# Half-width experts in the MoE pair loop: gate product on stacked hi/lo rows, with folding moved ahead of the SiLU

A Trainium2 kernel in raw Bass, reviewed for correctness before it was run.

## The reference

~~~python
import math
import jax, jax.numpy as jnp
from jax import lax
import numpy as np
D_MODEL = 1024
BATCH = 1
SEQ = 256
DEPTH = 2
PLE_DIM = 256
N_MIXERS = 2
N_EVEN = (DEPTH + 1) // 2
N_ODD = DEPTH // 2
DH = 64
N_HEADS = D_MODEL // (2 * DH)
QK_WIDTH = N_HEADS * 2 * DH
V_WIDTH = N_HEADS * 2 * DH
QKV_WIDTH = 2 * QK_WIDTH + V_WIDTH
ATTN_SCALE = 1.0 / math.sqrt(DH)
ROPE_THETA = 10000.0
Q_BLOCK = 128
POOL_WINDOWS = (2, 4, 8, 16)
N_GROUPS = len(POOL_WINDOWS)
GROUP_W = D_MODEL // N_GROUPS
D_FF = 2816
N_EXPERTS = 8
TOP_K = 2
D_FF_EXPERT = 3584
RMS_EPS = 1e-6
kernel_name = "hybrid_diffattn_pool_moe_ple"
def rms_norm(x, g, eps=RMS_EPS):
    xf = x.astype(jnp.float32)
    y = xf * lax.rsqrt(jnp.mean(xf * xf, axis=-1, keepdims=True) + eps)
    return (y * g.astype(jnp.float32)).astype(x.dtype)
def rope_tables(seq, dim):
    inv = 1.0 / (ROPE_THETA ** (jnp.arange(0, dim, 2, dtype=jnp.float32) / dim))
    ang = jnp.arange(seq, dtype=jnp.float32)[:, None] * inv[None, :]
    return jnp.cos(ang), jnp.sin(ang)
def apply_rope(x, cos, sin):
    c = cos[None, :, None, None, :].astype(x.dtype)
    s = sin[None, :, None, None, :].astype(x.dtype)
    x1, x2 = jnp.split(x, 2, axis=-1)
    return jnp.concatenate([x1 * c - x2 * s, x2 * c + x1 * s], axis=-1)
def diff_attention(xn, w_qkv, w_o, q_norm, k_norm, lq1, lk1, lq2, lk2, subln_g, lam_init):
    B, S, _ = xn.shape
    qkv = xn @ w_qkv
    q, k, v = jnp.split(qkv, [QK_WIDTH, 2 * QK_WIDTH], axis=-1)
    q = q.reshape(B, S, N_HEADS, 2, DH)
    k = k.reshape(B, S, N_HEADS, 2, DH)
    v = v.reshape(B, S, N_HEADS, 2 * DH)
    cos, sin = rope_tables(S, DH)
    q = apply_rope(rms_norm(q, q_norm), cos, sin)
    k = apply_rope(rms_norm(k, k_norm), cos, sin)
    lam = (jnp.exp(jnp.sum(lq1.astype(jnp.float32) * lk1.astype(jnp.float32)))
           - jnp.exp(jnp.sum(lq2.astype(jnp.float32) * lk2.astype(jnp.float32)))
           + lam_init)
    outs = []
    for blk in range(S // Q_BLOCK):
        q0 = blk * Q_BLOCK
        q1 = q0 + Q_BLOCK
        qb = q[:, q0:q1]
        kb = k[:, :q1]
        vb = v[:, :q1]
        s = jnp.einsum('bqhcd,bkhcd->bhcqk', qb, kb).astype(jnp.float32) * ATTN_SCALE
        mask = jnp.arange(q1)[None, :] <= jnp.arange(q0, q1)[:, None]
        s = jnp.where(mask, s, -jnp.inf)
        a = jax.nn.softmax(s, axis=-1)
        a = a[:, :, 0] - lam * a[:, :, 1]
        outs.append(jnp.einsum('bhqk,bkhe->bqhe', a.astype(vb.dtype), vb))
    o = jnp.concatenate(outs, axis=1)
    o = rms_norm(o, subln_g) * (1.0 - lam_init)
    return o.reshape(B, S, V_WIDTH) @ w_o
def pool_mixer(xn, w_pool, b_pool, scale):
    B, S, D = xn.shape
    xg = xn.reshape(B, S, N_GROUPS, GROUP_W).astype(jnp.float32)
    csum = jnp.cumsum(xg, axis=1)
    t = jnp.arange(S)
    outs = []
    for g, w in enumerate(POOL_WINDOWS):
        cg = csum[:, :, g]
        prev = jnp.pad(cg, ((0, 0), (w, 0), (0, 0)))[:, :S]
        cnt = jnp.minimum(t + 1, w).astype(jnp.float32)[None, :, None]
        outs.append((cg - prev) / cnt - xg[:, :, g])
    y = jnp.stack(outs, axis=2).astype(xn.dtype)
    y = jnp.einsum('bsgc,gce->bsge', y, w_pool) + b_pool
    return y.reshape(B, S, D) * scale
def swiglu(xn, w_gate, w_up, w_down):
    return (jax.nn.silu(xn @ w_gate) * (xn @ w_up)) @ w_down
def moe_swiglu(xn, w_router, w_gate, w_up, w_down):
    logits = (xn @ w_router).astype(jnp.float32)
    top_v, top_i = lax.top_k(logits, TOP_K)
    top_w = jax.nn.softmax(top_v, axis=-1)
    gates = jnp.sum(jax.nn.one_hot(top_i, N_EXPERTS, dtype=jnp.float32) * top_w[..., None], axis=-2)
    out = jnp.zeros_like(xn)
    for e in range(N_EXPERTS):
        ye = swiglu(xn, w_gate[e], w_up[e], w_down[e])
        out = out + gates[..., e:e + 1].astype(xn.dtype) * ye
    return out
def setup_inputs(seed: int = 0) -> dict:
    key = jax.random.key(seed)
    ks = iter(jax.random.split(key, 40))
    f32 = jnp.float32
    def w(shape, fan_in):
        return jax.random.normal(next(ks), shape, f32) * (fan_in ** -0.5)
    def gain(shape):
        return 1.0 + 0.02 * jax.random.normal(next(ks), shape, f32)
    return {
        "x": jax.random.normal(next(ks), (BATCH, SEQ, D_MODEL), f32),
        "p": jax.random.normal(next(ks), (DEPTH, BATCH, SEQ, PLE_DIM), f32),
        "norm_mix": gain((DEPTH, D_MODEL)),
        "norm_ffn": gain((DEPTH, D_MODEL)),
        "norm_ple": gain((DEPTH, D_MODEL)),
        "attn_w_qkv": w((N_EVEN, D_MODEL, QKV_WIDTH), D_MODEL),
        "attn_w_o": w((N_EVEN, V_WIDTH, D_MODEL), V_WIDTH),
        "attn_q_norm": gain((N_EVEN, DH)),
        "attn_k_norm": gain((N_EVEN, DH)),
        "attn_lambda_q1": 0.1 * jax.random.normal(next(ks), (N_EVEN, DH), f32),
        "attn_lambda_k1": 0.1 * jax.random.normal(next(ks), (N_EVEN, DH), f32),
        "attn_lambda_q2": 0.1 * jax.random.normal(next(ks), (N_EVEN, DH), f32),
        "attn_lambda_k2": 0.1 * jax.random.normal(next(ks), (N_EVEN, DH), f32),
        "attn_subln": gain((N_EVEN, 2 * DH)),
        "pool_w": w((N_ODD, N_GROUPS, GROUP_W, GROUP_W), GROUP_W),
        "pool_b": 0.02 * jax.random.normal(next(ks), (N_ODD, N_GROUPS, GROUP_W), f32),
        "pool_scale": 1.0 + 0.1 * jax.random.normal(next(ks), (N_ODD, D_MODEL), f32),
        "ffn_w_gate": w((N_EVEN, D_MODEL, D_FF), D_MODEL),
        "ffn_w_up": w((N_EVEN, D_MODEL, D_FF), D_MODEL),
        "ffn_w_down": w((N_EVEN, D_FF, D_MODEL), D_FF),
        "moe_router": w((N_ODD, D_MODEL, N_EXPERTS), D_MODEL),
        "moe_w_gate": w((N_ODD, N_EXPERTS, D_MODEL, D_FF_EXPERT), D_MODEL),
        "moe_w_up": w((N_ODD, N_EXPERTS, D_MODEL, D_FF_EXPERT), D_MODEL),
        "moe_w_down": w((N_ODD, N_EXPERTS, D_FF_EXPERT, D_MODEL), D_FF_EXPERT),
        "ple_w_proj": w((DEPTH, PLE_DIM, D_MODEL), PLE_DIM),
        "ple_w_gate": w((DEPTH, D_MODEL, D_MODEL), D_MODEL),
    }
def reference(x, p, norm_mix, norm_ffn, norm_ple,
              attn_w_qkv, attn_w_o, attn_q_norm, attn_k_norm,
              attn_lambda_q1, attn_lambda_k1, attn_lambda_q2, attn_lambda_k2, attn_subln,
              pool_w, pool_b, pool_scale,
              ffn_w_gate, ffn_w_up, ffn_w_down,
              moe_router, moe_w_gate, moe_w_up, moe_w_down,
              ple_w_proj, ple_w_gate):
    h = x
    for i in range(DEPTH):
        j = i // 2
        xn = rms_norm(h, norm_mix[i])
        if i % N_MIXERS == 0:
            lam_init = 0.8 - 0.6 * math.exp(-0.3 * i)
            mix = diff_attention(xn, attn_w_qkv[j], attn_w_o[j], attn_q_norm[j], attn_k_norm[j],
                                 attn_lambda_q1[j], attn_lambda_k1[j],
                                 attn_lambda_q2[j], attn_lambda_k2[j], attn_subln[j], lam_init)
        else:
            mix = pool_mixer(xn, pool_w[j], pool_b[j], pool_scale[j])
        h = h + mix
        xn = rms_norm(h, norm_ffn[i])
        if i % 2 == 0:
            ff = swiglu(xn, ffn_w_gate[j], ffn_w_up[j], ffn_w_down[j])
        else:
            ff = moe_swiglu(xn, moe_router[j], moe_w_gate[j], moe_w_up[j], moe_w_down[j])
        h = h + ff
        gate = jax.nn.sigmoid(rms_norm(h, norm_ple[i]) @ ple_w_gate[i])
        h = h + gate * (p[i].astype(h.dtype) @ ple_w_proj[i])
    return h
_drawn_inputs = setup_inputs
def setup_inputs(seed=0):
    import zlib
    import numpy as np
    out = dict(_drawn_inputs(seed))
    spreads = {}
    factors = {'norm_ple': 200.0,
     'attn_q_norm': 2.793,
     'attn_lambda_q1': 2.957,
     'attn_lambda_k1': 6.682,
     'attn_subln': 3.013,
     'pool_b': 19.354,
     'norm_ffn': 3.566,
     'attn_lambda_k2': 3.128,
     'pool_scale': 3.483}
    for name, (base, spread) in spreads.items():
        noise = np.random.default_rng([zlib.crc32(name.encode()), seed]).standard_normal(out[name].shape)
        drawn = base * np.exp(spread * noise) if base else spread * noise
        out[name] = __import__('jax').numpy.asarray(drawn.astype(out[name].dtype))
    for name, factor in factors.items():
        out[name] = (out[name] * factor).astype(out[name].dtype)
    return out
~~~

## The kernel before

This version passed the check below.

Parts that the change does not touch are left out, as marked.

~~~python
from contextlib import ExitStack
import concourse.bass as bass
from concourse import mybir
F32 = mybir.dt.float32
BF16 = mybir.dt.bfloat16
F32R = mybir.dt.float32r
I32 = mybir.dt.int32
U32 = mybir.dt.uint32
ALU = mybir.AluOpType
ACT = mybir.ActivationFunctionType
AX_X = mybir.AxisListType.X
P = 128
SEQ = 256
TT = SEQ // P
D = 1024
KD = D // P
DH = 64
HEADS = D // (2 * DH)
SUB = 2 * HEADS
NE = 8
FF = 2816
FE = 3584
PLE = 256
EPS = 1e-6
LAM_INIT = 0.2
SCALE = DH ** -0.5
MASKED = -1e30
UNIT = 2048
RAW = 7
SPLIT = 3
AHEAD = 2
U_QKV = 0
U_WO = 12
U_PROJ = 16
U_FFN = U_PROJ + 1
JF = FF // 256
U_PLE0 = U_FFN + 3 * JF
U_POOL = U_PLE0 + 5
U_MOE = U_POOL + 1
FB = FE // 512
PER_EXPERT = 6 * FB
U_TURN = U_MOE + PER_EXPERT - 2
EXTRA = 2
U_WIDE = U_TURN - RAW - EXTRA
SLOTS = P
FEW = SLOTS // 2
ROOM = (SLOTS, FEW, SLOTS, FEW, SLOTS, FEW, SLOTS, SLOTS)
SECOND = ((7, FEW), (1, FEW), (0, SLOTS), (3, FEW), (2, SLOTS), (5, FEW), (4, SLOTS), (0, SEQ), (6, SLOTS), (0, SEQ), (0, SEQ))
RANK_AT = (0, 5, 1, 6, 2, 7, 3, 4)
PLACES = NE + len(SECOND)
EXTRA_TURNS = 10
U_PAIR = U_TURN - 2 + 2 * PER_EXPERT
U_TAIL = U_PAIR + 2 + PER_EXPERT
DEEP = SPLIT + 1
def trunk(nc, dram):
    ctx = ExitStack()
    with ctx:
        def sb(name, shape, dt=F32):
            return ctx.enter_context(nc.sbuf_tensor(name, shape, dt))
        def sem(name):
            return ctx.enter_context(nc.semaphore(name))
# ... lines 62 to 68 left out
        with nc.sbuf_tensor("wide", [P, 6144], F32) as wide:
            pass
        with nc.sbuf_tensor("extra_raw", [P, EXTRA * UNIT], F32) as extra_raw:
# ... lines 72 to 74 left out
        with nc.sbuf_tensor("qk_scratch", [P, D], F32) as qk_scratch:
# ... lines 76 to 78 left out
        with nc.sbuf_tensor("k_pad", [P, HEADS, 2, SEQ], F32) as k_pad:
# ... lines 80 to 95 left out
        with nc.sbuf_tensor("rope_g", [P, 2, TT, 4, DH // 2], F32) as rope_g:
# ... lines 97 to 130 left out
        with nc.sbuf_tensor("o_scratch", [P, 512], F32) as o_scratch:
# ... lines 132 to 135 left out
        ps = ctx.enter_context(nc.psum_tensor("ps", [P, 8, 512], F32))
        qkv = wide[:, :].rearrange("p (t n) -> p t n", t=TT)
        q_t = xs[:, :, :].rearrange("p t n -> p (t n)").rearrange("p (h s) -> p h s", h=HEADS)
        gain_bc = [wide[:, 0:D], wide[:, D:2 * D]]
        scale_bc = wide[:, 2 * D:3 * D]
        bias_bc = wide[:, 3 * D:4 * D]
        band_hi = xe[:, 0:D].rearrange("p (g s) -> p g s", g=4)
        band_own = xe[:, D:2 * D].rearrange("p (g s) -> p g s", g=4)
        xe_parts, xb_parts = (x[:, :].rearrange("p (c h s) -> p c h s", c=KD, h=2) for x in (xe, xb))
        few_t = p_t_hi[:, 0, :]
        few_hidden = few_t.rearrange("p (c h s) -> p c h s", c=4, h=2)
        picks_t = p_t_lo[:, 0, :]
        Y_BANKS = (6, 3)
        sort_cols = tmp[:, 1024:1024 + 8 * NE]
        sort_key, sort_rank, sort_count, sort_over = (sort_cols[:, n * NE:(n + 1) * NE] for n in range(4))
        sort_order = tmp[:, 1024 + 4 * NE:1024 + 4 * NE + PLACES]
        sort_own = tmp[:, 1088:1088 + PLACES * NE].rearrange("p (a e) -> p a e", a=PLACES)
        sort_work = tmp[:, 1280:1280 + TT * PLACES * NE].rearrange("p (t a e) -> p t a e", t=TT, a=PLACES)
        iota_next = tmp[:, 1664:1664 + SLOTS]
        band_lo = pick_t[:, 0:64].rearrange("p (g s) -> p g s", g=4)
        early = wide[:, 4 * D:5 * D]
        p_sb = qkv[:, :, 2 * D:2 * D + 512].rearrange("p l (t n) -> p l t n", t=TT)
# ... lines 158 to 177 left out
        (hi_ready, lo_ready, unit_used,
         x_landed0, x_landed1, gain_row_landed, gain_turned, gain_col_ready, half_landed, half_hi, half_lo, p_landed, gain_landed0, gain_landed1, small_landed, scale_landed, bias_landed, consts_ready, rows_split_hi, rows_split_lo, gain_cols_landed, xs_gained, router_gained, mixed, y_half,
         dve_chain, pool_chain, tile0_used, counts_inverted, bands_ready, mixer_scaled,
         p_transposed, p_hi_ready, p_lo_ready,
         squares_ready, mean_ready, rstd_ready, xs_ready, xs_transposed, xt_hi_ready, xt_lo_ready,
         resid_ready, block_copied,
         rope_g_ready, qk_squares, qk_mean, qk_rstd, qk_rotated, q_transposed, k_transposed, q_copied, k_top_copied, k_bottom_copied, k_zeroed,
         lam_summed, lam_exp, lam_ready,
         scores_ready, shift_ready, exp_ready, probs_ready, probs_transposed, probs_t_copied,
         av_ready, av_copied,
         o_squares, o_mean, o_rstd, o_normed, o_transposed, o_hi_ready, o_lo_ready, wo_ready,
         early_ready, early_copied, silu_ready, hidden_ready, hidden_transposed, ht_hi_ready, ht_lo_ready, sig_ready, projected,
         biased, pooled, pool_hi, pool_lo,
         gate_copied, up_copied, gate_summed, up_summed, router_hi_ready, router_lo_ready, routed, logits_t_ready, logits_ready, gap_ready, gap_exp, mask_ready, counted, more_ready,
         rows_hi, rows_lo,
         pick_ready, gathered, xe_hi_ready, xe_lo_ready, pick_transposed, pick_t_copied,
         y_hi_ready, y_lo_ready, scattered, added, stored) = (sem(n) for n in """
         hi_ready lo_ready unit_used
         x_landed0 x_landed1 gain_row_landed gain_turned gain_col_ready half_landed half_hi half_lo p_landed gain_landed0 gain_landed1 small_landed scale_landed bias_landed consts_ready rows_split_hi rows_split_lo gain_cols_landed xs_gained router_gained mixed y_half
         dve_chain pool_chain tile0_used counts_inverted bands_ready mixer_scaled
         p_transposed p_hi_ready p_lo_ready
         squares_ready mean_ready rstd_ready xs_ready xs_transposed xt_hi_ready xt_lo_ready
         resid_ready block_copied
         rope_g_ready qk_squares qk_mean qk_rstd qk_rotated q_transposed k_transposed q_copied k_top_copied k_bottom_copied k_zeroed
         lam_summed lam_exp lam_ready
         scores_ready shift_ready exp_ready probs_ready probs_transposed probs_t_copied
         av_ready av_copied
         o_squares o_mean o_rstd o_normed o_transposed o_hi_ready o_lo_ready wo_ready
         early_ready early_copied silu_ready hidden_ready hidden_transposed ht_hi_ready ht_lo_ready sig_ready projected
         biased pooled pool_hi pool_lo
         gate_copied up_copied gate_summed up_summed router_hi_ready router_lo_ready routed logits_t_ready logits_ready gap_ready gap_exp mask_ready counted more_ready
         rows_hi rows_lo
         pick_ready gathered xe_hi_ready xe_lo_ready pick_transposed pick_t_copied
         y_hi_ready y_lo_ready scattered added stored""".split())
        gain_landed = [gain_landed0, gain_landed1]
        x_landed = [x_landed0, x_landed1]
        def in_wide(u):
            return U_WIDE <= u < U_WIDE + EXTRA
        def ring(u):
            return u if u < U_WIDE else u - EXTRA
        COLUMNS = (2, 3, 4, 5)
# ... lines 219 to 243 left out
        def split_hi(u, k=0, by=None):
# ... lines 245 to 251 left out
            if by is not None:
# ... lines 253 to 260 left out
                return
            nc.scalar.activation(hi, raw_slot(u), ACT.Copy).then_inc(hi_ready, 1)
        def split_lo(u, k=0, by=None):
            nc.vector.wait_ge(hi_ready, u + 1 + rounds(u, k))
# ... lines 265 to 277 left out
            nc.vector.tensor_tensor(lo, raw_slot(u), hi.bitcast(F32),
                                    ALU.subtract).then_inc(lo_ready, 1)
        def split_wait(eng, u, k=0):
            eng.wait_ge(lo_ready, u + 1 + rounds(u, k))
# ... lines 282 to 450 left out
        XT_OF = {0: 0, 1: 1, 2: 2, 4: 3, 5: 4}
        NORM_BANKS = {n: (5, 6, 3, 4) if n == 5 else (4, 5, 6, 7) for n in XT_OF}
        FREE_BANK = {1: 2, 4: 3}
        PROJ_BANKS = ((0, 1, 2, 3), (0, 1, 2, 7))
        GATE_BANKS = ((4, 5, 6, 7), (5, 6, 3, 4))
        BUFS = 3
        GRANULES = {9: 4, 10: 2, 11: 1, 12: 1, 13: 1, 14: 1, 15: 1, 16: 1, 17: 1}
        DEFERRED = (2, 4, 5)
        BY_TILE, BY_HALF = ((0, 0), (0, 1), (1, 0), (1, 1)), ((0, 0), (1, 0), (0, 1), (1, 1))
        QUARTERS = {0: BY_TILE, 1: BY_TILE, 2: BY_TILE, 3: BY_HALF, 4: BY_TILE, 5: BY_HALF}
        TURNED = {0: BY_TILE, 1: BY_TILE, 2: BY_HALF, 4: BY_HALF, 5: BY_HALF}
        XS_AT = {0: 0, 1: 4, 4: 8, 5: 12}
# ... lines 463 to 465 left out
        PIECE_BANKS = (5, 2, 5, 2)
        PAIR_BLOCKS = [(f, e) for f in range(FB) for e in range(2)]
        SCATTERS = {(0, 1, 1): (-1, 0), (0, 1, 3): (-1, 1), (0, 1, 5): (-1, 2), (1, 0, 1): (-1, 3),
                    (1, 0, 5): (0, 0), (1, 1, 1): (0, 1), (1, 1, 3): (0, 2), (1, 1, 5): (0, 3)}
        LAST_SCATTERS = {(1, 1): (-1, 0), (1, 3): (-1, 1), (1, 5): (-1, 2), (2, 1): (-1, 3),
# ... lines 471 to 491 left out
        HEAD_TILES = TT * HEADS
# ... lines 493 to 507 left out
        O_BANKS = (6, 3, 4, 5)
        @block.tensor
        def _(pe):
# ... lines 511 to 751 left out
            transpose_o(3)
            wo_second(1, 0)
            wo_second(0, 1)
            unit(U_WO + 3)
            for c in range(4):
                if c == 3:
                    transpose_norm(1, (0, 1), warm=False)
                last = product(ps[:, 3, :], acts(4 + c, 1), weights(U_WO + 3, c, 0, 512, 512), False, c == 3)
            last.then_inc(unit_used, 1)
            def hidden_rows(n):
                return hidden.rearrange("q (h p c) -> q h p c", h=2, c=2)[:, n // 2, :, n % 2]
            def transpose_hidden(g, k=0, few=False):
                pe.wait_ge(hidden_ready, g + 1 + FB * k)
                pe.wait_ge(ht_lo_ready, g + FB * k)
                for n in range(4):
                    if few:
                        last = nc.tensor.matmul(ps[:, 2, n * FEW:(n + 1) * FEW], hidden_rows(n), fold[:, :],
                                                start=True, stop=True)
                        continue
                    last = nc.tensor.transpose(ps[:, 2, n * P:(n + 1) * P], hidden_rows(n), ident[:, :])
                last.then_inc(hidden_transposed, 1)
            def dense_in(j):
                for n, freed in ((0, gate_summed), (1, up_summed)):
                    u = dense_group(j) + n
                    unit(u)
                    if j:
                        pe.wait_ge(freed, j)
                    for half in range(2):
                        for c in range(KD):
# ... lines 781 to 790 left out
            def dense_out(j):
                u = dense_down(j)
                unit(u)
                pe.wait_ge(ht_lo_ready, j + 1)
                for tt in range(TT):
                    for half in range(2):
# ... lines 797 to 800 left out
                    if j == JF - 1 and tt == 0:
                        last.then_inc(tile0_used, 1)
                last.then_inc(unit_used, 2 if j == JF - 1 else 1)
            pe.wait_ge(resid_ready, 2)
            pe.wait_ge(p_lo_ready, 2)
            unit(U_PROJ)
            for half in range(2):
                for c in range(2):
                    last = project_part(0, 0, half, c, U_PROJ)
                last.then_inc(unit_used if half else early_ready, 1)
            pe.wait_ge(resid_ready, 4)
            keep_clock(2, 16)
            transpose_norm(1, (2, 3))
            pe.wait_ge(early_copied, 2)
            for j in range(JF):
                dense_in(j)
# ... lines 817 to 819 left out
            unit(U_PLE0)
            pe.wait_ge(up_summed, JF)
            project(0, 1, U_PLE0)
            dense_out(JF - 1)
            transpose_norm(2, (0, 1, 2))
            gates(0, U_PLE0 + 1)
            pe.wait_ge(sig_ready, 3)
            keep_clock(4, 60)
            pe.wait_ge(bands_ready, 1)
            pe.wait_ge(sig_ready, 4)
            for c in range(KD):
                g, bank, first = c // 2, c, slice(c * P, (c + 1) * P)
                if c % 4 == 0:
                    pe.wait_ge(rows_lo, 1 + c // 4)
                if c == 2:
                    pe.wait_ge(projected, 4)
                nc.tensor.matmul(ps[:, bank, 0:SEQ], a_hi[:, first], band_hi[:, g, :], start=True, stop=False)
                nc.tensor.matmul(ps[:, bank, 0:SEQ], a_lo[:, first], band_hi[:, g, :], start=False, stop=False)
# ... lines 838 to 897 left out
            def gather_piece(i, k, ht_done):
# ... lines 899 to 904 left out
                if i == 1:
                    pe.wait_ge(ht_lo_ready, ht_done)
                if i > 1:
                    pe.wait_ge(xe_lo_ready, at + i - 1)
# ... lines 909 to 925 left out
            def product_few(out, x, w, first, last):
                nc.tensor.matmul(out, x, w[0], start=first, stop=False)
                return nc.tensor.matmul(out, x, w[1], start=False, stop=last)
            def down(u, f, half, g, t, k=0, end=False, h_t=(h_t_hi, h_t_lo), few=False):
                unit(u, k)
                pe.wait_ge(ht_lo_ready, g + 1 + FB * k)
                for n in range(2):
                    for c in range(2):
# ... lines 934 to 940 left out
                    if end and n == 0:
                        last.then_inc(y_half, 1)
                last.then_inc(unit_used, 1)
            def gate_or_up(u, n, half, x, g, k=0, few=False):
                unit(u, k)
                if half == 0:
                    pe.wait_ge((silu_ready, hidden_ready)[n], g + FB * k)
                for c in range(4):
                    d, w = 4 * half + c, weights(u, c, 0, 512, 512)
                    if few and n == 1:
                        both = x[:, 2 * d * P + FEW:2 * d * P + FEW + P]
                        last = product_few(ps[:, n, :], both, w, d == 0, d == KD - 1)
                    else:
                        rows = x[:, 2 * d * P:(2 * d + 1) * P], x[:, (2 * d + 1) * P:(2 * d + 2) * P]
                        last = product(ps[:, n, :], rows, w, d == 0, d == KD - 1)
                last.then_inc(unit_used, 1)
            def transpose_picks(k, experts):
                pe.wait_ge(added, 4 + 4 * k)
                for e in range(experts):
# ... lines 960 to 988 left out
            def pair(k, first=False):
                for f, e in PAIR_BLOCKS:
# ... lines 991 to 994 left out
                        if (f, e, at) in SCATTERS:
                            t, q = SCATTERS[f, e, at]
                            if not (first and t < 0):
                                scatter(q, t, k)
                    for n in range(2):
                        for half in range(2):
                            if f == 0 and e == 0 and n == 0:
                                pe.wait_ge(xe_lo_ready, 2 * half + 4 + 2 * k)
                            gate_or_up(u + 2 * n + half, n, half, x, g, k, few)
                            if n == 0 and half == 1:
                                if f == 0 and e == 0:
                                    pe.wait_ge(xe_lo_ready, 6 + 2 * k)
                                transpose_hidden(g - 1, k, few=e == 1)
                            if f == 3 and e == 0 and n == 1 and half == 0:
                                transpose_picks(k, 2)
                            if f == FB - 1 and e == 1 and n == 1:
                                gather_piece(half, k + 2, g + FB * k)
                            between(2 * n + half)
                    if bare:
                        continue
                    if f == 1:
                        if e or not first:
# ... lines 1017 to 1098 left out
        def _(act):
            def used(u, k=0):
                act.wait_ge(unit_used, u + 1 + rounds(u, k))
            scratch = [tmp[:, 512:1024], tmp[:, 1024:1536], tmp[:, 1536:2048], xe[:, 0:512]]
# ... lines 1103 to 1133 left out
            FIRST = ((0, 0), (1, 0), (0, 1), (1, 1))
# ... lines 1135 to 1195 left out
            def copy_av(m):
                act.wait_ge(av_ready, 4 * (m + 1))
                nc.scalar.activation(o_of(m), ps[:, 7, :], ACT.Copy).then_inc(av_copied, 1)
            def square_o(m):
                act.wait_ge(av_copied, m + 1)
# ... lines 1201 to 1207 left out
            for u in range(6):
# ... lines 1209 to 1216 left out
                if u == 3:
                    for layer in range(2):
                        act.wait_ge(p_transposed, layer + 1)
                        nc.scalar.activation(p_t_hi[:, layer, :], ps[:, 6 + layer, :], ACT.Copy).then_inc(p_hi_ready, 1)
                if u == 4:
                    copy_k_top(0)
                if u == 5:
                    evict_block(2)
            for k in range(12):
# ... lines 1226 to 1241 left out
                if k == 9:
                    copy_k_top(1)
                    nc.scalar.activation(k_pad[DH:P, 4:8, 1, :], ps[DH:P, 0:2, :].rearrange("p b (h n) -> p (b h) n", h=2),
                                         ACT.Copy).then_inc(k_bottom_copied, 1)
                    split_hi(U_WO + 1)
                if k == 11:
# ... lines 1248 to 1271 left out
                if i == HEAD_TILES + 1:
                    turned_o_hi(2)
            turned_o_hi(3)
            split_hi(U_PROJ)
            def silus(g, u, k=0):
                used(u, k)
                if g:
                    act.wait_ge(hidden_ready, g + FB * k)
                nc.scalar.activation(silu, ps[:, 0, :], ACT.Silu).then_inc(silu_ready, 1)
            def hidden_hi(g, k=0, to=h_t_hi[:, :], few=False):
                act.wait_ge(hidden_transposed, g - JF + 1 + FB * k)
                if few:
                    nc.scalar.activation(few_hidden[:, :, 0, :], ps[:, 2, 0:4 * FEW].rearrange("p (c s) -> p c s", c=4),
                                         ACT.Copy).then_inc(ht_hi_ready, 1)
                    return
                nc.scalar.activation(to, ps[:, 2, :], ACT.Copy).then_inc(ht_hi_ready, 1)
            square_norm(1, quarters=(0, 1))
            split_hi(U_FFN)
            square_norm(1, quarters=(2,))
            transposed_hi(1, (0, 1))
            square_norm(1, quarters=(3,))
            act.wait_ge(o_transposed, 4)
            for half in range(2):
                if half:
                    used(U_PROJ)
                else:
                    act.wait_ge(early_ready, 1)
                nc.scalar.activation(early[:, 512 * half:512 * half + 512], ps[:, PROJ_BANKS[0][half], :],
                                     ACT.Copy).then_inc(early_copied, 1)
            transposed_hi(1, (2, 3))
            split_hi(U_FFN + 1)
            for j in range(JF):
# ... lines 1304 to 1306 left out
                if j:
                    act.wait_ge(gate_summed, j)
                nc.scalar.activation(two(low_part[0]), parts(0, 1), ACT.Copy).then_inc(gate_copied, 1)
                act.wait_ge(gate_summed, j + 1)
                if j:
                    act.wait_ge(hidden_ready, j)
                nc.scalar.activation(silu, summed[0], ACT.Silu).then_inc(silu_ready, 1)
                if j == 7:
                    act.wait_ge(router_gained, 1)
                    nc.scalar.activation(router_hi[:, 0:KD * NE], router[:, :], ACT.Copy).then_inc(router_hi_ready, 1)
                split_hi(u + 1 + AHEAD)
                used(u + 1)
                if j:
                    act.wait_ge(up_summed, j)
                nc.scalar.activation(two(low_part[1]), parts(1, 1), ACT.Copy).then_inc(up_copied, 1)
                if j:
                    split_hi(u + 2 + AHEAD)
                act.wait_ge(hidden_ready, j + 1)
                if j:
                    used(dense_down(j - 1))
                nc.scalar.activation(h_t_hi[:, :], hidden, ACT.Copy).then_inc(ht_hi_ready, 1)
            split_hi(dense_down(JF - 1) + AHEAD, by=(2, 0))
            square_norm(2, quarters=(0, 1))
# ... lines 1330 to 1333 left out
            def rows_high(q):
                act.wait_ge(rstd_ready, 2 * 3 + q // 2 + 1)
                nc.scalar.activation(a_hi[:, 512 * q:512 * q + 512], resid_flat[:, 512 * q:512 * q + 512],
                                     ACT.Copy, scale=rstd[:, 8 + q // 2:9 + q // 2]).then_inc(rows_hi, 1)
            split_hi(U_PLE0 + 1 + AHEAD, by=(2, 0))
            split_hi(U_PLE0 + 2 + AHEAD, by=(2, 4))
# ... lines 1340 to 1346 left out
            for g in range(4):
                act.wait_ge(pooled, g + 1 if g < 2 else 4)
                nc.scalar.activation(pool_half(y_hi, a_hi, g), pooled_in(g), ACT.Copy).then_inc(pool_hi, 1)
            split_hi(U_MOE)
            split_hi(U_MOE + 1)
# ... lines 1352 to 1361 left out
            act.wait_ge(routed, 1)
            nc.scalar.activation(logits_t, ps[0:NE, 0, 0:SEQ], ACT.Copy).then_inc(logits_t_ready, 1)
            for q in range(1, 4):
                scale_rows(q)
# ... lines 1366 to 1368 left out
            def tokens_hi():
                for b in range(2):
                    act.wait_ge(gathered, b + 1)
                    nc.scalar.activation(xe_parts[:, 4 * b:4 * b + 4, 0, :], bank4(5 + b), ACT.Copy).then_inc(xe_hi_ready, 1)
            def piece_hi(i, k):
                act.wait_ge(gathered, 3 + i + 2 * k)
# ... lines 1375 to 1377 left out
            def result_hi(u, t, k=0, free=True):
                used(u, k)
                if free:
                    act.wait_ge(scattered, 4 * t + 4 * k)
                nc.scalar.activation(y_hi[:, :].rearrange("p (b n) -> p b n", b=2), y_of(t), ACT.Copy).then_inc(y_hi_ready, 1)
            def copy_picks(k, cols, experts):
                act.wait_ge(pick_transposed, k)
                nc.scalar.activation(picks_t[:, cols], ps[:, 5, 0:cols.stop - cols.start],
                                     ACT.Copy).then_inc(pick_t_copied, experts)
            def first_turn():
                for f in range(FB):
# ... lines 1389 to 1411 left out
            def pair(k, first=False):
                for f, e in PAIR_BLOCKS:
                    g, u = block_at_seq(f, e), pair_unit(f, e, first)
                    for n in range(4 if first and f == 0 and e == 0 else 6):
                        split_hi(u + n + AHEAD + 1, k)
                        if f == 0 and e == 1 and n == 0 and not first:
                            result_hi(u - 1, -1, k)
                        if f == 1 and e == 0 and n == 2:
                            result_hi(u - 1, 0, k, free=not first)
                        if n == 2:
                            hidden_hi(g - 1, k, few=e == 1)
                            silus(g, u + 1, k)
                        if f == 3 and e == 0 and n == 3:
                            act.wait_ge(scattered, 4 + 4 * k)
                            copy_picks(3 + k, slice(0, 2 * TT * P), 2)
                        if f == FB - 1 and e == 1 and n == 3:
                            used(u + 3, k)
                            piece_hi(0, k + 2)
                            piece_hi(1, k + 2)
                        if f == FB - 1 and e == 1 and n == 5:
                            piece_hi(2, k + 2)
                            piece_hi(3, k + 2)
# ... lines 1434 to 1451 left out
            for tt in range(TT):
                act.wait_ge(xs_ready, XS_AT[4] + 2 * tt + 2)
                nc.scalar.activation(a_hi[:, tt * D:(tt + 1) * D], xs[:, tt, :], ACT.Copy).then_inc(rows_split_hi, 1)
            first_turn()
            act.wait_ge(more_ready, 1)
# ... lines 1457 to 1465 left out
            for n in range(2):
                if n == 0:
                    act.wait_ge(y_half, 1)
                else:
                    used(U_TAIL + 1, turns - 1)
                nc.scalar.activation(y_hi[:, 512 * n:512 * n + 512], ps[:, 3 + n, :], ACT.Copy).then_inc(y_hi_ready, 1)
            split_hi(U_TAIL + 1 + AHEAD, turns - 1, by=(5, 0))
            transposed_hi(5)
# ... lines 1474 to 1480 left out
            for h, bank in enumerate((GATE_BANKS[1][3], GATE_BANKS[1][0])):
                used(U_TAIL + 5 + h, turns - 1)
                nc.scalar.activation(sig[1][:, 256 * h:256 * h + 256], ps[:, bank, 0:256], ACT.Sigmoid,
                                     scale=rstd[:, 9:10]).then_inc(sig_ready, 1)
        @block.vector
        def _(dve):
            chain = [0]
            def then(ins):
                chain[0] += 1
                ins.then_inc(dve_chain, 1)
                dve.wait_ge(dve_chain, chain[0])
            def used(u, k=0):
                dve.wait_ge(unit_used, u + 1 + rounds(u, k))
            def norm_mean(n, tt):
# ... lines 1495 to 1512 left out
            def transposed_lo(n, quarters=range(4)):
                for q in quarters:
                    tt, b = TURNED[n][q]
                    dve.wait_ge(xt_hi_ready, 4 * XT_OF[n] + q + 1)
                    nc.vector.tensor_tensor(quarter(a_lo, tt, b), bank4(NORM_BANKS[n][q]),
                                            quarter(a_hi, tt, b).bitcast(F32), ALU.subtract).then_inc(xt_lo_ready, 1)
            def mean_of(at, n, width):
                return nc.vector.tensor_scalar(mean_sq[:, at:at + n], mean_sq[:, at:at + n], 1.0 / width, EPS,
                                               ALU.mult, ALU.add)
            FIRST = ((0, 0), (1, 0), (0, 1), (1, 1))
# ... lines 1523 to 1649 left out
            def turned_o_lo(m):
                dve.wait_ge(o_hi_ready, m + 1)
                nc.vector.scalar_tensor_tensor(out=quarter(a_lo, m % 2, m // 2), in0=bank4(O_BANKS[m]),
                                               scalar=sub_gain[:, 0:1], in1=quarter(a_hi, m % 2, m // 2).bitcast(F32),
                                               op0=ALU.mult, op1=ALU.subtract).then_inc(o_lo_ready, 1)
            def split_lo_half(u, half):
                cols = slice(1024 * half, 1024 * half + 1024)
# ... lines 1657 to 1738 left out
            add_projection(2)
            def hiddens(g, u, k=0):
                used(u, k)
                dve.wait_ge(silu_ready, g + 1 + FB * k)
                if g > JF:
                    dve.wait_ge(hidden_transposed, g - JF + FB * k)
                elif g:
                    dve.wait_ge(ht_lo_ready, g)
                nc.vector.tensor_tensor(hidden, silu, ps[:, 1, :], ALU.mult).then_inc(hidden_ready, 1)
            def hidden_lo(g, k=0, to=(h_t_hi[:, :], h_t_lo[:, :]), few=False):
                dve.wait_ge(ht_hi_ready, g + 1 + FB * k)
                if few:
                    nc.vector.tensor_tensor(few_hidden[:, :, 1, :], ps[:, 2, 0:4 * FEW].rearrange("p (c s) -> p c s", c=4),
                                            few_hidden[:, :, 0, :].bitcast(F32), ALU.subtract).then_inc(ht_lo_ready, 1)
                    return
                nc.vector.tensor_tensor(to[1], ps[:, 2, :], to[0].bitcast(F32),
                                        ALU.subtract).then_inc(ht_lo_ready, 1)
            split_lo_half(U_FFN, 0)
            add_projection(3)
            transposed_lo(1, (0, 1))
            norm_mean(1, 1)
            norm_quarter(1, 2)
            norm_quarter(1, 3)
            split_lo_half(U_FFN, 1).then_inc(lo_ready, 1)
# ... lines 1763 to 1766 left out
            for j in range(JF):
# ... lines 1768 to 1770 left out
                if j:
                    dve.wait_ge(silu_ready, j)
                add_parts(0).then_inc(gate_summed, 1)
                split_lo(u + 1 + AHEAD)
                dve.wait_ge(up_copied, j + 1)
                if j:
                    dve.wait_ge(hidden_ready, j)
                add_parts(1).then_inc(up_summed, 1)
                dve.wait_ge(up_summed, j + 1)
                dve.wait_ge(silu_ready, j + 1)
                if j:
                    dve.wait_ge(ht_lo_ready, j)
                nc.vector.tensor_tensor(hidden, silu, summed[1], ALU.mult).then_inc(hidden_ready, 1)
                if j == 6:
                    dve.wait_ge(gain_cols_landed, 16 * len(COLUMNS))
# ... lines 1786 to 1788 left out
                if j == 8:
                    dve.wait_ge(router_hi_ready, 1)
                    nc.vector.tensor_tensor(router_lo[:, 0:KD * NE], router[:, :], router_hi[:, 0:KD * NE].bitcast(F32),
                                            ALU.subtract).then_inc(router_lo_ready, 1)
                if j:
                    split_lo(u + 2 + AHEAD)
                dve.wait_ge(ht_hi_ready, j + 1)
                nc.vector.tensor_tensor(h_t_lo[:, :], hidden, h_t_hi[:, :].bitcast(F32),
                                        ALU.subtract).then_inc(ht_lo_ready, 1)
            split_lo(dense_down(JF - 1) + AHEAD, by=(2, 0))
            for tt in range(TT):
# ... lines 1800 to 1808 left out
            def add_gated(layer, n, tiles=range(TT)):
                for tt in tiles:
                    q = 2 * n + tt
                    dve.wait_ge(sig_ready, 4 * layer + q + 1)
                    p = ps[:, PROJ_BANKS[layer][2 * tt + n], :]
                    if layer == 0 and tt == 0:
                        p = early[:, 512 * n:512 * n + 512]
                        dve.wait_ge(early_copied, 2)
                    nc.vector.tensor_tensor(sig[tt], sig[tt], p, ALU.mult).then_inc(projected, 1)
                    dve.wait_ge(projected, 4 * layer + q + 1)
                    r = resid[:, tt, 512 * n:512 * n + 512]
                    nc.vector.tensor_tensor(r, r, sig[tt], ALU.add).then_inc(resid_ready, 1)
# ... lines 1821 to 1825 left out
            def rows_low(q):
                cols = slice(512 * q, 512 * q + 512)
                dve.wait_ge(rows_hi, q + 1)
                nc.vector.scalar_tensor_tensor(out=a_lo[:, cols], in0=resid_flat[:, cols], scalar=rstd[:, 8 + q // 2:9 + q // 2],
                                               in1=a_hi[:, cols].bitcast(F32), op0=ALU.mult,
                                               op1=ALU.subtract).then_inc(rows_lo, 1)
            split_lo(U_PLE0 + 1 + AHEAD, by=(2, 0))
            split_lo(U_PLE0 + 2 + AHEAD, by=(2, 4))
# ... lines 1834 to 1937 left out
            def tokens_lo(b):
                dve.wait_ge(xe_hi_ready, b + 1)
                hi, lo = (xe_parts[:, 4 * b:4 * b + 4, h, :] for h in range(2))
                nc.vector.tensor_tensor(lo, bank4(5 + b), hi.bitcast(F32), ALU.subtract).then_inc(xe_lo_ready, 1)
            def piece_lo(i, k):
                dve.wait_ge(xe_hi_ready, 3 + i + 2 * k)
# ... lines 1944 to 1947 left out
            def result_lo(t, k=0):
                dve.wait_ge(y_hi_ready, t + 1 + k)
                nc.vector.tensor_tensor(y_lo[:, :].rearrange("p (b n) -> p b n", b=2), y_of(t),
                                        y_hi[:, :].bitcast(F32).rearrange("p (b n) -> p b n", b=2),
                                        ALU.subtract).then_inc(y_lo_ready, 1)
            def add_result(q, t, k=0):
                tt, half = q // 2, q % 2
# ... lines 1955 to 1978 left out
            def rows_lo_of(tt):
                dve.wait_ge(rows_split_hi, tt + 1)
                cols = slice(tt * D, (tt + 1) * D)
                nc.vector.tensor_tensor(a_lo[:, cols], xs[:, tt, :], a_hi[:, cols].bitcast(F32),
                                        ALU.subtract).then_inc(rows_split_lo, 1)
            def first_turn():
                for f in range(FB):
# ... lines 1986 to 2012 left out
            def pair(k, slots, first=False):
                for f, e in PAIR_BLOCKS:
                    g, u = block_at_seq(f, e), pair_unit(f, e, first)
                    bare = first and f == 0 and e == 0
                    for n in range(4 if bare else 6):
                        split_lo(u + n + AHEAD + 1, k)
                        if f == 0 and e == 1 and n == 0 and not first:
                            result_lo(-1, k)
                        if f == 1 and e == 0 and n == 2:
                            result_lo(0, k)
                        if n == 2:
                            hidden_lo(g - 1, k, few=e == 1)
                        if n == (3 if bare else 4):
                            hiddens(g, u + 3, k)
                        if (f, e, n) in SCATTERS:
                            t, q = SCATTERS[f, e, n]
                            if not (first and t < 0):
                                add_result(q, t, k)
                        if f == 3 and e == 1 and n == 3:
                            dve.wait_ge(pick_transposed, 3 + k)
                            picks(3, 0, k, slots)
                        if f == 4 and e == 0 and n == 3:
# ... lines 2035 to 2070 left out
            for n in range(2):
                dve.wait_ge(y_hi_ready, turns + n + 1)
                cols = slice(512 * n, 512 * n + 512)
                nc.vector.tensor_tensor(y_lo[:, cols], ps[:, 3 + n, :], y_hi[:, cols].bitcast(F32),
                                        ALU.subtract).then_inc(y_lo_ready, 1)
            def add_last(q):
                tt, n = QUARTERS[5][q]
# ... lines 2078 to 2095 left out
            for h in range(2):
                dve.wait_ge(sig_ready, 8 + h)
                s = sig[1][:, 256 * h:256 * h + 256]
                nc.vector.tensor_tensor(s, s, ps[:, PROJ_BANKS[1][3], 256 * h:256 * h + 256], ALU.mult).then_inc(projected, 1)
                dve.wait_ge(projected, 8 + h)
                r = resid[:, 1, 512 + 256 * h:512 + 256 * h + 256]
                nc.vector.tensor_tensor(r, r, s, ALU.add).then_inc(resid_ready, 1)
# ... lines 2103 to 2201 left out
_INS = ["x", "p", "norm_mix", "norm_ffn", "norm_ple", "attn_w_qkv", "attn_w_o", "attn_q_norm", "attn_k_norm",
# ... lines 2203 to 2205 left out
def kernel(**inputs):
# ... lines 2207 to 2216 left out
    for key, a in arrays.items():
        dram[key[3:-5]] = nc.dram_tensor(key, a.shape, mybir.dt.from_np(a.dtype), kind="ExternalInput").ap()
    dram["out"] = nc.dram_tensor("out_0_dram", (1, SEQ, D), F32, kind="ExternalOutput").ap()
# ... lines 2220 to 2223 left out
~~~

## The change

For experts with 64 slots, the up product already runs with the high and low token halves stacked into one 128-row operand. The change does the same for the gate product, which saves tensor-engine work. SiLU is not linear, so the raw gate and up rows are copied to SBUF, and both are folded and transposed by matmuls with `fold` into the two halves of PSUM bank 2. SiLU, the product with up, and the high/low split then run on the folded 256 columns, with two free pieces of `xs` as staging and two new semaphores for the hand-offs.

~~~diff
--- before.py
+++ after.py
@@ -144,8 +144,9 @@
         xe_parts, xb_parts = (x[:, :].rearrange("p (c h s) -> p c h s", c=KD, h=2) for x in (xe, xb))
         few_t = p_t_hi[:, 0, :]
         few_hidden = few_t.rearrange("p (c h s) -> p c h s", c=4, h=2)
         picks_t = p_t_lo[:, 0, :]
+        few_silu, few_product = xs[:, 0, 0:4 * FEW], xs[:, 0, 4 * FEW:8 * FEW]
         Y_BANKS = (6, 3)
         sort_cols = tmp[:, 1024:1024 + 8 * NE]
         sort_key, sort_rank, sort_count, sort_over = (sort_cols[:, n * NE:(n + 1) * NE] for n in range(4))
         sort_order = tmp[:, 1024 + 4 * NE:1024 + 4 * NE + PLACES]
@@ -185,9 +186,9 @@
          lam_summed, lam_exp, lam_ready,
          scores_ready, shift_ready, exp_ready, probs_ready, probs_transposed, probs_t_copied,
          av_ready, av_copied,
          o_squares, o_mean, o_rstd, o_normed, o_transposed, o_hi_ready, o_lo_ready, wo_ready,
-         early_ready, early_copied, silu_ready, hidden_ready, hidden_transposed, ht_hi_ready, ht_lo_ready, sig_ready, projected,
+         few_silu_ready, few_product_ready, early_ready, early_copied, silu_ready, hidden_ready, hidden_transposed, ht_hi_ready, ht_lo_ready, sig_ready, projected,
          biased, pooled, pool_hi, pool_lo,
          gate_copied, up_copied, gate_summed, up_summed, router_hi_ready, router_lo_ready, routed, logits_t_ready, logits_ready, gap_ready, gap_exp, mask_ready, counted, more_ready,
          rows_hi, rows_lo,
          pick_ready, gathered, xe_hi_ready, xe_lo_ready, pick_transposed, pick_t_copied,
@@ -202,9 +203,9 @@
          lam_summed lam_exp lam_ready
          scores_ready shift_ready exp_ready probs_ready probs_transposed probs_t_copied
          av_ready av_copied
          o_squares o_mean o_rstd o_normed o_transposed o_hi_ready o_lo_ready wo_ready
-         early_ready early_copied silu_ready hidden_ready hidden_transposed ht_hi_ready ht_lo_ready sig_ready projected
+         few_silu_ready few_product_ready early_ready early_copied silu_ready hidden_ready hidden_transposed ht_hi_ready ht_lo_ready sig_ready projected
          biased pooled pool_hi pool_lo
          gate_copied up_copied gate_summed up_summed router_hi_ready router_lo_ready routed logits_t_ready logits_ready gap_ready gap_exp mask_ready counted more_ready
          rows_hi rows_lo
          pick_ready gathered xe_hi_ready xe_lo_ready pick_transposed pick_t_copied
@@ -757,19 +758,24 @@
                 if c == 3:
                     transpose_norm(1, (0, 1), warm=False)
                 last = product(ps[:, 3, :], acts(4 + c, 1), weights(U_WO + 3, c, 0, 512, 512), False, c == 3)
             last.then_inc(unit_used, 1)
-            def hidden_rows(n):
-                return hidden.rearrange("q (h p c) -> q h p c", h=2, c=2)[:, n // 2, :, n % 2]
-            def transpose_hidden(g, k=0, few=False):
+            def turned_columns(of, n):
+                return of.rearrange("q (h p c) -> q h p c", h=2, c=2)[:, n // 2, :, n % 2]
+            def transpose_hidden(g, k=0):
                 pe.wait_ge(hidden_ready, g + 1 + FB * k)
                 pe.wait_ge(ht_lo_ready, g + FB * k)
                 for n in range(4):
-                    if few:
-                        last = nc.tensor.matmul(ps[:, 2, n * FEW:(n + 1) * FEW], hidden_rows(n), fold[:, :],
+                    last = nc.tensor.transpose(ps[:, 2, n * P:(n + 1) * P], turned_columns(hidden, n), ident[:, :])
+                last.then_inc(hidden_transposed, 1)
+            def fold_few(g, k=0):
+                pe.wait_ge(silu_ready, g + 1 + FB * k)
+                pe.wait_ge(hidden_ready, g + 1 + FB * k)
+                pe.wait_ge(ht_lo_ready, g + FB * k)
+                for at, of in ((0, silu), (4 * FEW, hidden)):
+                    for n in range(4):
+                        last = nc.tensor.matmul(ps[:, 2, at + n * FEW:at + (n + 1) * FEW], turned_columns(of, n), fold[:, :],
                                                 start=True, stop=True)
-                        continue
-                    last = nc.tensor.transpose(ps[:, 2, n * P:(n + 1) * P], hidden_rows(n), ident[:, :])
                 last.then_inc(hidden_transposed, 1)
             def dense_in(j):
                 for n, freed in ((0, gate_summed), (1, up_summed)):
                     u = dense_group(j) + n
@@ -946,9 +952,9 @@
                 if half == 0:
                     pe.wait_ge((silu_ready, hidden_ready)[n], g + FB * k)
                 for c in range(4):
                     d, w = 4 * half + c, weights(u, c, 0, 512, 512)
-                    if few and n == 1:
+                    if few:
                         both = x[:, 2 * d * P + FEW:2 * d * P + FEW + P]
                         last = product_few(ps[:, n, :], both, w, d == 0, d == KD - 1)
                     else:
                         rows = x[:, 2 * d * P:(2 * d + 1) * P], x[:, (2 * d + 1) * P:(2 * d + 2) * P]
@@ -1000,12 +1006,14 @@
                         for half in range(2):
                             if f == 0 and e == 0 and n == 0:
                                 pe.wait_ge(xe_lo_ready, 2 * half + 4 + 2 * k)
                             gate_or_up(u + 2 * n + half, n, half, x, g, k, few)
-                            if n == 0 and half == 1:
-                                if f == 0 and e == 0:
+                            if n == 0 and half == 0 and e:
+                                fold_few(g - 1, k)
+                            if n == 0 and half == 1 and not e:
+                                if f == 0:
                                     pe.wait_ge(xe_lo_ready, 6 + 2 * k)
-                                transpose_hidden(g - 1, k, few=e == 1)
+                                transpose_hidden(g - 1, k)
                             if f == 3 and e == 0 and n == 1 and half == 0:
                                 transpose_picks(k, 2)
                             if f == FB - 1 and e == 1 and n == 1:
                                 gather_piece(half, k + 2, g + FB * k)
@@ -1277,14 +1285,25 @@
                 used(u, k)
                 if g:
                     act.wait_ge(hidden_ready, g + FB * k)
                 nc.scalar.activation(silu, ps[:, 0, :], ACT.Silu).then_inc(silu_ready, 1)
-            def hidden_hi(g, k=0, to=h_t_hi[:, :], few=False):
+            def copy_few_gate(g, u, k):
+                used(u, k)
+                act.wait_ge(hidden_ready, g + FB * k)
+                nc.scalar.activation(silu, ps[:, 0, :], ACT.Copy).then_inc(silu_ready, 1)
+            def copy_few_up(g, u, k):
+                used(u, k)
+                act.wait_ge(hidden_transposed, g - JF + FB * k)
+                nc.scalar.activation(hidden, ps[:, 1, :], ACT.Copy).then_inc(hidden_ready, 1)
+            def silus_few(g, f, k):
                 act.wait_ge(hidden_transposed, g - JF + 1 + FB * k)
-                if few:
-                    nc.scalar.activation(few_hidden[:, :, 0, :], ps[:, 2, 0:4 * FEW].rearrange("p (c s) -> p c s", c=4),
-                                         ACT.Copy).then_inc(ht_hi_ready, 1)
-                    return
+                nc.scalar.activation(few_silu, ps[:, 2, 0:4 * FEW], ACT.Silu).then_inc(few_silu_ready, 2)
+            def few_hi(f, k):
+                act.wait_ge(few_product_ready, 2 * f + 2 + FB * k)
+                nc.scalar.activation(few_hidden[:, :, 0, :], few_product.rearrange("p (c s) -> p c s", c=4),
+                                     ACT.Copy).then_inc(ht_hi_ready, 1)
+            def hidden_hi(g, k=0, to=h_t_hi[:, :]):
+                act.wait_ge(hidden_transposed, g - JF + 1 + FB * k)
                 nc.scalar.activation(to, ps[:, 2, :], ACT.Copy).then_inc(ht_hi_ready, 1)
             square_norm(1, quarters=(0, 1))
             split_hi(U_FFN)
             square_norm(1, quarters=(2,))
@@ -1417,11 +1436,18 @@
                         if f == 0 and e == 1 and n == 0 and not first:
                             result_hi(u - 1, -1, k)
                         if f == 1 and e == 0 and n == 2:
                             result_hi(u - 1, 0, k, free=not first)
-                        if n == 2:
-                            hidden_hi(g - 1, k, few=e == 1)
+                        if n == 1 and e:
+                            silus_few(g - 1, f, k)
+                        if n == 2 and e:
+                            few_hi(f, k)
                             silus(g, u + 1, k)
+                        if n == 2 and not e:
+                            hidden_hi(g - 1, k)
+                            copy_few_gate(g, u + 1, k)
+                        if n == (3 if first and f == 0 else 4) and not e:
+                            copy_few_up(g, u + 3, k)
                         if f == 3 and e == 0 and n == 3:
                             act.wait_ge(scattered, 4 + 4 * k)
                             copy_picks(3 + k, slice(0, 2 * TT * P), 2)
                         if f == FB - 1 and e == 1 and n == 3:
@@ -1744,14 +1770,17 @@
                     dve.wait_ge(hidden_transposed, g - JF + FB * k)
                 elif g:
                     dve.wait_ge(ht_lo_ready, g)
                 nc.vector.tensor_tensor(hidden, silu, ps[:, 1, :], ALU.mult).then_inc(hidden_ready, 1)
-            def hidden_lo(g, k=0, to=(h_t_hi[:, :], h_t_lo[:, :]), few=False):
+            def hiddens_few(f, k):
+                dve.wait_ge(few_silu_ready, 2 * f + 2 + FB * k)
+                nc.vector.tensor_tensor(few_product, few_silu, ps[:, 2, 4 * FEW:8 * FEW], ALU.mult).then_inc(few_product_ready, 2)
+            def few_lo(g, k):
                 dve.wait_ge(ht_hi_ready, g + 1 + FB * k)
-                if few:
-                    nc.vector.tensor_tensor(few_hidden[:, :, 1, :], ps[:, 2, 0:4 * FEW].rearrange("p (c s) -> p c s", c=4),
-                                            few_hidden[:, :, 0, :].bitcast(F32), ALU.subtract).then_inc(ht_lo_ready, 1)
-                    return
+                nc.vector.tensor_tensor(few_hidden[:, :, 1, :], few_product.rearrange("p (c s) -> p c s", c=4),
+                                        few_hidden[:, :, 0, :].bitcast(F32), ALU.subtract).then_inc(ht_lo_ready, 1)
+            def hidden_lo(g, k=0, to=(h_t_hi[:, :], h_t_lo[:, :])):
+                dve.wait_ge(ht_hi_ready, g + 1 + FB * k)
                 nc.vector.tensor_tensor(to[1], ps[:, 2, :], to[0].bitcast(F32),
                                         ALU.subtract).then_inc(ht_lo_ready, 1)
             split_lo_half(U_FFN, 0)
             add_projection(3)
@@ -2019,11 +2048,15 @@
                         if f == 0 and e == 1 and n == 0 and not first:
                             result_lo(-1, k)
                         if f == 1 and e == 0 and n == 2:
                             result_lo(0, k)
-                        if n == 2:
-                            hidden_lo(g - 1, k, few=e == 1)
-                        if n == (3 if bare else 4):
+                        if n == 1 and e:
+                            hiddens_few(f, k)
+                        if n == 3 and e:
+                            few_lo(g - 1, k)
+                        if n == 2 and not e:
+                            hidden_lo(g - 1, k)
+                        if n == 4 and e:
                             hiddens(g, u + 3, k)
                         if (f, e, n) in SCATTERS:
                             t, q = SCATTERS[f, e, n]
                             if not (first and t < 0):
~~~

## The check

The check is the build for the chip, then a run in the instruction-level simulator with its race detector on. The run must end, and the outputs must be finite and agree with the reference within bounds. The ways it can end:

A. it passes
B. a data race: two accesses to the same memory (SBUF, PSUM or DRAM) that nothing orders, a PSUM bank conflict among them
C. a semaphore race: a wait that different increments can meet, or an increment or clear that is not ordered with a wait and can change what the wait sees
D. deadlock or hang: instructions wait on each other for ever, whether the build finds the cycle, the simulator stops, or the run times out
E. NaN or inf turns up in an output or on the way
F. wrong values: finite, but they differ from the reference by more than the check allows
G. a read of memory that was never written or still holds another tile's data, or an access out of bounds
H. the build refuses the kernel: no space, an operand or instruction that the hardware rules do not allow, or a check of the builder such as low-precision accumulation
I. the chip stops the program with an error

## The review, before the run

**Layout and algebra.** For a few block, `both = x[:, 2 * d * P + FEW:2 * d * P + FEW + P]` takes hi slots 64..127 and lo slots 0..63. Rows q and q+64 of the output are therefore the hi and lo contributions of one token. The up product already relied on this together with `fold`. Folding the raw gate before `ACT.Silu` is correct. Bank 2 holds 4×64 gate columns and 4×64 up columns, exactly 512 fp32. The eight matmuls are each start/stop, so clearing bits across the bank harms nothing.

**`silu` buffer (now read by PE).** `silus(g)` at e=1 waits only `hidden_ready >= g`, which no longer means the buffer was read. It is still safe: ACT ran `silus_few` one step earlier, at n=1, and that waits for `hidden_transposed`, which is raised after the fold. `copy_few_gate` at e=0 waits `hidden_ready >= g`, which is DVE's `hiddens` of the e=1 block before. Safe.

**`hidden` buffer and `hidden_ready` (two engines increment it).** ACT increments it for e=0 and DVE for e=1.
- `hiddens(g+1)` waits for the transpose count of block g. That fold waited for ACT's increment.
- `copy_few_up(g+2)` waits for the transpose of g+1, which waited for DVE's increment.

The increments form one chain, so no wait can be met by the wrong one.

**Banks 0 and 1.** The next gate waits `silu_ready >= g` and the next up waits `hidden_ready >= g`. Both counters still rise once per block, after the bank has been read.

**Bank 2.**
- `fold_few` waits `ht_lo_ready` for the block before, so `hidden_lo` has finished with the bank.
- ACT reads columns 0:256. DVE reads 256:512 only after `few_silu_ready`, so the two engines never read the bank together.
- The next PE writer is `transpose_hidden` or `gather_piece(1)`, which waits for the few block's `ht_lo_ready`. `few_lo` follows `few_hi`, which follows `hiddens_few`, so DVE's read of the bank is done.

**New semaphore counts.** Each pair adds 7×2 = 14, and k advances by 2 per pair, so FB·k is 0, 14, 28. The wait `2 * f + 2 + FB * k` is met by exactly one increment. That k starts at 0 and steps by 2 agrees with `y_hi_ready >= t + 1 + k`. The name list and the string list receive the two names at the same place. The listed names now number about 115 of the 256 semaphores on the core, of which some are reserved.

**`few_silu`, `few_product` in `xs[:, 0, 0:512]`.** The rows of `xs` are split into `a_hi` before `first_turn` and into `a_lo` in it. Gathers need `rows_split_lo`, so every earlier reader is ordered before the first `silus_few`. Between blocks, `few_hi` waits for DVE's product before ACT rewrites `few_silu`. `few_lo(f-1)` precedes `hiddens_few(f)` on DVE. Norm 5 rewrites `xs` after the tail, downstream of these reads. A use of `xs` during the pairs in omitted lines would break this.

**`few_hidden`.** The down of few block f-1 appears to run in block (f,0), from the unit counts 4 + 13·6 = 82. PE issues it before the fold in (f,1) that leads to the rewrite.

**Deadlock.** The tightest place is block (6,1).
- PE's `gather_piece(1)` waits for `few_lo`, now at n=3.
- DVE first does `split_lo(u+6)`, which needs ACT's `split_hi(u+6)`. ACT issues that before its `piece_hi` waits, and it needs a unit no later than u+3, already used.
- `few_hi` ran at n=2.

There is no cycle. At n=1, ACT splits u+4 before waiting for the fold, and PE needs only units already split. The bare block has four units, and `copy_few_up` moves to n=3 there.

**Dtypes and build rules.** `silu` and `hidden` are both read by DVE without a bitcast, so F32. The product has one PSUM operand. Increments of 2 on ACT already exist. Leftover callers passing `few=` to `hidden_hi` would break the build, but the block before the tail is e=1, so none is needed.

**Least trusted.** The reuse of `xs`, with part of its other users out of view, and the longer life of `silu`.

A 0.83, B 0.05, C 0.02, D 0.04, E 0.01, F 0.02, G 0.01, H 0.015, I 0.005

Forecast: A

## The result

The version passed the check. It also gave the right result on a Trainium2 chip.

## Which parts matter

Each of these was run through the same check:

- the change without its part at lines 1281 to 1424 (from `def hidden_hi(g, k=0, to=h_t_hi[:, :], few=False):`) of the kernel before: deadlocked ("DeadlockException: Deadlock detected! / simulate(): machine quiescent with 9 timeline(s) still parked — deadlock: /   core 0 I-11016: parked on SemWait { wait: SyncWait { sync_type: semaphore, id: 111, ant_name: Some("unit_used"), wait_mode: sem_ge_imm, wait_value: Some(102), wait_reg: None }, receive_overhead_ns: 8 }")
- the change without its part at lines 1748 to 2025 (from `def hidden_lo(g, k=0, to=(h_t_hi[:, :], h_t_lo[:, :]), few=False):`) of the kernel before: failed with a data race ("PsumBankConflict: PSUM bank conflict (core 0): DVE READ(ps) and the earlier Activation READ(ps) both use PSUM bank 1, partitions 0-31, and nothing orders them: the earlier instruction is Activation instruction #349 and engine DVE is only synchronized with Activation instructions through #348. Two engines may not access one 2048-byte PSUM bank within the same 32-partition quadrant at the same time, reads included and whether or not their bytes overlap (here partitions 0-127 on Activation and 0-127 on DVE): the bank is one single-ported RAM per partition a")

## Why

The gate product of a 64-slot expert now leaves partial sums for each token in two rows, as the up product already did. Raw gate must be folded before SiLU, and raw up before it meets the folded SiLU in the product. The code does this: `copy_few_gate` and `copy_few_up` use `ACT.Copy`, `fold_few` folds both, and only `few_silu` gets `ACT.Silu`. Keeping `Silu` in the first copy would have summed two SiLUs of partial values (not run).

**Who evicts bank 1.** For e=0, ACT now reads `ps[:, 1, :]` in `copy_few_up`. For e=1, DVE still reads it in `hiddens`. DVE's guard changed from `n == (3 if bare else 4)` to `n == 4 and e`, so each block has one reader.

Across blocks the order is: ACT's read raises `hidden_ready`, PE waits on it before the next up product, that product raises `unit_used`, and DVE waits on that. The run without the DVE part decides this point. DVE's old `hiddens` then ran for e=0 too, after the same unit as ACT's copy, and the tool reported `PsumBankConflict` on bank 1, DVE READ against Activation READ.

**Who raises `hidden_ready` for e=0.** Only `copy_few_up` does now. In the run without the ACT part nobody did. PE's `fold_few` in block (0,1) comes after the first gate half and waits `hidden_ready` for block (0,0). DVE's next increment stands at n=4 of block (0,1), behind `hiddens_few` at n=1, which waits for `few_silu_ready`, and that is never raised either. These are missing increments, not a cycle.

The reported wait, `unit_used` at 102, fits. `U_TURN` is 96 and the bare block takes 96 to 99, so block (0,1) starts at 100. PE finishes unit 100, and 101 is never used. This assumes that `pair_unit` and `rounds` together start the count at `U_TURN`; both bodies are left out. The message does not name the parked engine.

**Two incrementers on `hidden_ready`.** `hiddens` and `copy_few_up` each wait for `hidden_transposed` of the preceding block, and PE's fold or transpose of that block waited for its `hidden_ready`. The increments form one chain. The wait in `copy_few_up` repeats one that ACT has already made: `hidden_hi(g - 1, k)` at n=2 waits for the same count of `hidden_transposed`, so ACT does not overwrite `hidden` while PE reads it.

**Bank 2.** The folds fill 4·64 + 4·64 = 512 columns. ACT reads the first half. DVE reads the second only after `few_silu_ready`, which ACT raises on completing its read. Waiting on `hidden_transposed` in `hiddens_few` instead would let both engines read one bank unordered (not run), the same kind of conflict as the one shown. The next fold or transpose waits `ht_lo_ready`. `few_lo` raises it on DVE after `hiddens_few`.

**Staging in `xs`.** `few_lo` of one block waits for `few_hi` and raises `ht_lo_ready`; PE's next `fold_few` waits for that, and `hiddens_few` of the next block waits behind that fold through `hidden_transposed`, `silus_few` and `few_silu_ready`, so `few_product` is not rewritten early. `few_hi` waits for the product, so ACT rewrites `few_silu` only after DVE has read it. The pass with the race detector on covers the users of `xs` that are left out.

**Counts.** Seven few blocks of 2 give 14 per pair, and `FB * k` with k rising by 2 gives 14. Each wait `2 * f + 2 + FB * k` therefore matches one increment.

**Not settled.** No run drops the PE part alone, moves the staging buffers, or measures time. Why `fold_few` stands after the first gate half is therefore not shown.

## On a chip

The version is reported right on a Trainium2 chip, so the pass did carry over; how many chip runs there were is not shown. A simulator pass in general leaves real engine timing open, and the Trainium skill's page "PSUM — Partial Sum Buffer" states that two engines meeting in one bank and quadrant, reads included, raise an error, and that colliding reads mostly return wrong data. The orders for banks 1 and 2 rest on the semaphores in the code, not on timing.

## The review in hindsight

The forecast of A was right. The deciding step was the one on `hidden_ready`: "ACT increments it for e=0 and DVE for e=1", followed by the chain through the transpose counts. In the run without the ACT part, which also lost `silus_few` and `few_hi`, nothing incremented it for e=0 and the kernel deadlocked.

There is a real gap. The paragraph on banks 0 and 1 asked only whether the bank was read before PE wrote it again. It did not ask whether ACT and DVE could read bank 1 together, although the review asked that very question for bank 2. The run without the DVE part failed exactly there. The line that closes it is `if n == 4 and e:` before `hiddens(g, u + 3, k)`, together with the path from `hidden_ready` through the next up product to `unit_used`. The conclusion holds, but that line was not quoted for it.

The review named `xs` and the longer life of `silu` as least trusted. No run shows a fault in either.

## What to carry to other kernels

When the eviction of a PSUM bank moves to another engine for some blocks, check that the old reader is switched off for exactly those blocks. Two engines released by the same semaphore to read one bank and quadrant, with nothing else ordering them, are a bank conflict, as the run without the DVE part showed. Check also that the new reader raises every counter the old one raised for those blocks, since a missing increment parks the consumer, as the run without the ACT part showed. Where two engines read halves of one bank in the same quadrant, let the second wait for the first one's completion, not for the producer alone.
